# A change to a kernel

A Trainium2 kernel in raw Bass. Each change is traced through the code before it is run; then its result is given, and at the end why.

## The inputs

From the reference program:

~~~python
D_MODEL = 1024
BATCH = 1
SEQ = 512
DEPTH = 2
HEAD_DIM = 64
N_HEADS = D_MODEL // HEAD_DIM
MOBA_HEADS = N_HEADS // 4
DIL_HEADS = N_HEADS - MOBA_HEADS
SB_HEAD_DIM = 128
SB_HEADS = D_MODEL // SB_HEAD_DIM
MOBA_BLOCK = 256
MOBA_TOPK = 3
DILATED_PAIRS = ((128, 1), (512, 4), (2048, 16))
Q_BLOCK = 128
SB_GROUP_BLOCKS = 8
SB_CUM = 64
FFN_DIM = ((8 * D_MODEL // 3 + 127) // 128) * 128
CONV_WIDTH = 3
ROPE_THETA = 10000.0
LN_EPS = 1e-5
N_EVEN = (DEPTH + 1) // 2
N_ODD = DEPTH // 2
DEEPNORM_ALPHA = (2 * DEPTH) ** 0.25
DEEPNORM_BETA = (8 * DEPTH) ** -0.25
kernel_name = "hybrid_moba_dilated_stickbreak_convffn"
_drawn_inputs = setup_inputs
def setup_inputs(seed: int = 0) -> dict:
    key = jax.random.key(seed)
    ks = jax.random.split(key, 20)
    D, F = D_MODEL, FFN_DIM
    sd = D ** -0.5
    def qkv_weight(k0, n):
        a, b, c = jax.random.split(k0, 3)
        wq = jax.random.normal(a, (n, D, D), jnp.float32) * sd
        wk = jax.random.normal(b, (n, D, D), jnp.float32) * sd
        wv = jax.random.normal(c, (n, D, D), jnp.float32) * sd * DEEPNORM_BETA
        return jnp.concatenate([wq, wk, wv], axis=-1)
    return {
        "x": jax.random.normal(ks[0], (BATCH, SEQ, D), jnp.float32),
        "w_qkv_ab": qkv_weight(ks[1], N_EVEN),
        "w_o_ab": jax.random.normal(ks[2], (N_EVEN, D, D), jnp.float32) * sd * DEEPNORM_BETA,
        "w_qkv_c": qkv_weight(ks[3], N_ODD),
        "w_o_c": jax.random.normal(ks[4], (N_ODD, D, D), jnp.float32) * sd * DEEPNORM_BETA,
        "ln_mix_g": 1.0 + 0.02 * jax.random.normal(ks[5], (DEPTH, D), jnp.float32),
        "ln_mix_b": 0.02 * jax.random.normal(ks[6], (DEPTH, D), jnp.float32),
        "w_up": jax.random.normal(ks[7], (DEPTH, D, 2 * F), jnp.float32) * sd * DEEPNORM_BETA,
        "conv_w": jax.random.normal(ks[8], (DEPTH, CONV_WIDTH, 2 * F), jnp.float32) * CONV_WIDTH ** -0.5,
        "conv_b": 0.01 * jax.random.normal(ks[9], (DEPTH, 2 * F), jnp.float32),
        "w_down": jax.random.normal(ks[10], (DEPTH, F, D), jnp.float32) * F ** -0.5 * DEEPNORM_BETA,
        "ln_ffn_g": 1.0 + 0.02 * jax.random.normal(ks[11], (DEPTH, D), jnp.float32),
        "ln_ffn_b": 0.02 * jax.random.normal(ks[12], (DEPTH, D), jnp.float32),
    }
def setup_inputs(seed=0):
    import zlib
    import numpy as np
    out = dict(_drawn_inputs(seed))
    spreads = {}
    factors = {'conv_b': 29.443}
    for name, (base, spread) in spreads.items():
        noise = np.random.default_rng([zlib.crc32(name.encode()), seed]).standard_normal(out[name].shape)
        drawn = base * np.exp(spread * noise) if base else spread * noise
        out[name] = __import__('jax').numpy.asarray(drawn.astype(out[name].dtype))
    for name, factor in factors.items():
        out[name] = (out[name] * factor).astype(out[name].dtype)
    return out
~~~

## The kernel

This version passes the check below. Parts that the changes do not touch are left out, as marked.

~~~python
from contextlib import ExitStack
from itertools import chain
import concourse.bass as bass
from concourse import mybir
F32 = mybir.dt.float32
F32R = mybir.dt.float32r
ACT = mybir.ActivationFunctionType
ALU = mybir.AluOpType
P = 128
S, D, DEPTH = 512, 1024, 2
F = ((8 * D // 3 + 127) // 128) * 128
KD = D // P
KF = F // P
NT = S // P
# ... lines 15 to 18 left out
SB_SCALE = 128 ** -0.5
MOBA_SCALE = 64 ** -0.5
FORBID = 1e30
UNIT = D
N_V, N_QK, N_O, N_UP, N_DN = KD // 2, NPOS, KD // 2, KF, KF // 2
AT_V = 1
AT_QK = N_V
# ... lines 26 to 34 left out
FIRST = 2
# ... lines 36 to 44 left out
def build(nc, x_in, w_stream, ident_in, rope_in, mask_in, tri_in, conv_in, ln_in, out):
    ctx = ExitStack()
    with ctx:
        def sb(name, shape, dt=F32, stack=ctx):
            return stack.enter_context(nc.sbuf_tensor(name, shape, dt))
        def sem(name):
            return ctx.enter_context(nc.semaphore(name))
        bank = [ctx.enter_context(nc.psum_tensor(f"bank{b}", [P, 512], F32)) for b in range(8)]
# ... lines 53 to 69 left out
        ident = sb("ident", [P, P])
# ... lines 71 to 73 left out
        with ExitStack() as st:
            v_all = sb("v_all", [P, NT, D], stack=st)
            v_pos = [sb(f"v_pos{s}", [P, NT, P], stack=st) for s in range(2)]
            probs_t = [sb(f"probs_t{h}", [P, NT, S], stack=st) for h in range(2)]
            qa = [sb(f"qa{s}", [P, S], stack=st) for s in range(2)]
            ka = [sb(f"ka{s}", [P, S], stack=st) for s in range(2)]
            probs = [[sb(f"probs{h}{s}", [P, S], stack=st) for s in range(2)] for h in range(2)]
            with ExitStack() as ev:
                rope = sb("rope", [P, 2, S], stack=ev)
                masks = sb("masks", [P, 2, S], stack=ev)
                qc = sb("qc", [P, S], stack=ev)
                qs = sb("qs", [P, S], stack=ev)
                kc = sb("kc", [P, S], stack=ev)
# ... lines 87 to 114 left out
        w_used = sem("w_used")
        x_full = [sem(f"x_full{t}") for t in range(NT)]
# ... lines 117 to 130 left out
        class Phase:
            def __init__(self, tag, names):
                self.by = {n: sem(f"{tag}_{n}") for n in names.split()}
            def __getitem__(self, n):
                return self.by[n]
        N_LAST = Phase("n", "scaled shifted")
# ... lines 137 to 161 left out
        def _(sp):
# ... lines 163 to 185 left out
            def swaps(i):
                swap(qs, qc, A[0]["q_cp"], A[0]["q_sw"], i)
                swap(ks, kc, A[0]["k_cp"], A[0]["k_sw"], i)
            ahead = AT_QK + 3
# ... lines 190 to 201 left out
            for t in range(NT - 1):
# ... lines 203 to 207 left out
            for g in range(2):
                part = slice(g * HALF, (g + 1) * HALF)
                sp.wait_ge(N[-1]["xn"], 2 + g)
                sp.dma_start(out[(NT - 1) * P:NT * P, part], x[:, NT - 1, part]).then_inc(out_done, 16)
            sp.wait_ge(out_done, 16 * (NT + 1))
        @block.gpsimd
        def _(pool):
            def rest(c, it=0):
                s = c % 2
                for u in range(2):
                    pool.wait_ge(hi_ready, 2 * (whole(c) + 2 * it) + u + 1)
                    part = slice(u * UNIT, (u + 1) * UNIT)
                    pool.tensor_tensor(w_lo[slot(c)][:, part], w_raw[s][:, part],
                                       w_hi[slot(c)][:, part].bitcast(F32), ALU.subtract).then_inc(lo_ready, 1)
            def rotate_q(slot, i):
                a = A[0]
                pool.wait_ge(a["q_sw"], 32 * (i + 1))
                for n, (t, tab) in enumerate(((qc, 0), (qs, 1))):
                    pool.tensor_tensor(t[:, :], t[:, :], rope[:, tab, :], ALU.mult).then_inc(a["q_m"], 1)
                pool.wait_ge(a["q_m"], 2 * i + 2)
                pool.tensor_tensor(qa[slot][:, :], qc[:, :], qs[:, :], ALU.add).then_inc(a["q_ok"], 1)
                pool.wait_ge(a["q_ok"], i + 1)
            for l in range(DEPTH):
                b = l * PER_LAYER
                for c in range(AT_QK + 2):
                    rest(b + c)
                    if l == 0 and c == 1:
                        pool.wait_ge(even_full, 32)
# ... lines 236 to 248 stand in the diff
                position(6, 0, True)
                position(7, 0, False)
                rest(b + AT_O + 2)
                rest(b + AT_O + 3)
                rest(b + AT_UP)
                rest(b + AT_UP + 1)
                w, u = W[l], U[l]
                def token_sum(j):
                    pool.wait_ge(T[2 * l + 1]["lo"], 2 * j + 2)
                    pool.tensor_tensor(x_raw[:, j, :, :], xt_hi[:, :, j * P:(j + 1) * P].bitcast(F32),
                                       xt_lo[:, :, j * P:(j + 1) * P].bitcast(F32), ALU.add).then_inc(w["x"], 1)
                def t_rest(row, j, seen):
                    part = slice(j * P, (j + 1) * P)
# ... lines 262 to 274 left out
                pool.wait_ge(N[2 * l]["xn"], NT)
# ... lines 276 to 291 left out
                rest(b + AT_DN)
                gate(KF - 1)
                for c in range(b + AT_DN + 1, b + PER_LAYER):
                    rest(c)
# ... lines 296 to 299 left out
        def _(act):
            def heads(c, it=0, used=True):
                act.wait_ge(raw_full[c % 2], filled(c, it))
                if used:
                    act.wait_ge(w_used, c + 2 * it - 1)
                act.activation(w_hi[slot(c)][:, :], w_raw[c % 2][:, :], ACT.Copy).then_inc(hi_ready, 2)
# ... lines 306 to 308 left out
            def xt_heads(i, t):
                act.wait_ge(T[i]["mm"], t + 1)
                for g in range(2):
                    act.activation(xt_hi[:, 4 * g:4 * g + 4, t * P:(t + 1) * P],
                                   bank[2 * t + g][:, :].rearrange("p (k q) -> p k q", k=4),
                                   ACT.Copy).then_inc(T[i]["hi"], 1)
            def norm_stats(i, t):
# ... lines 316 to 320 left out
                act.activation(stat[:, t, 4:5], stat[:, t, 3:4], ACT.Ln, bias=eps[:, 0:1],
                               scale=4.0 / D).then_inc(n["lv"], 1)
                act.wait_ge(n["lv"], t + 1)
                act.activation(stat[:, t, 5:6], stat[:, t, 4:5], ACT.Exp, scale=-0.5).then_inc(n["y0"], 1)
            def values(l):
                for t in range(NT):
                    if t < NT - 1:
                        act.wait_ge(V[l]["rows"], t + 1)
                    else:
                        act.wait_ge(w_used, l * PER_LAYER + AT_QK + 1)
                    act.activation(v_all[:, t, 0:HALF], bank[2 * t][:, :], ACT.Copy).then_inc(V[l]["act"], 1)
            def turn_out(a, j, g, dense):
                act.wait_ge(a["t_mm"], g + 1)
                act.activation(probs_t[0][:, 0:j + 1, j * P:(j + 1) * P],
                               bank[turn_bank(j, dense)][:, 0:(j + 1) * P].rearrange("p (k q) -> p k q", q=P),
                               ACT.Copy).then_inc(a["tev_a"], 1)
            def out_heads(a, i, slot):
                act.wait_ge(a["pv"], i + 1)
                act.activation(a_hi[:, bass.ds(i, 1), :],
                               bank[6 + slot][:, :].rearrange("p (a q) -> p a q", a=1),
                               ACT.Copy).then_inc(a["ot_hi"], 1)
            def even_body(b, c, it, dense, before):
                a = A[0]
                i = c + 2 * it
                def exps(qi):
                    L = (qi + 1) * P
                    for h in range(2):
                        act.wait_ge(a["s_rd"], 8 * i + 2 * qi + h + 1)
                        e, m = probs[h][qi % 2][:, 0:L], sm[:, h, qi % 2, :]
                        act.activation(e, e, ACT.Exp, bias=m[:, 0:1], scale=-1.0,
                                       accum_out=m[:, 1:2]).then_inc(a["ex"], 1)
                def divide(qi):
# ... lines 353 to 380 stand in the diff
                def soft_part(j):
                    g, L = 4 * i + j, (j + 1) * P
                    e = soft[j % 2][:, 0:L]
                    act.wait_ge(a["zm"], g + 1)
                    act.activation(e, bank[2 + j % 2][:, 0:L], ACT.Abs).then_inc(a["ab"], 1)
                    act.wait_ge(a["ab"], g + 1)
                    act.activation(e, e, ACT.Exp, scale=-1.0).then_inc(a["e1"], 1)
                    act.wait_ge(a["e1"], g + 1)
                    act.activation(e, e, ACT.Ln, bias=1.0).then_inc(a["ln"], 1)
                def weight_part(j):
                    g, L = 4 * i + j, (j + 1) * P
                    act.wait_ge(a["rr"], g + 1)
                    act.activation(probs[0][j % 2][:, 0:L], probs[0][j % 2][:, 0:L], ACT.Exp).then_inc(a["p_ok"], 1)
# ... lines 394 to 396 left out
                heads(b + AT_QK + c + 2, it)
                if before:
                    out_heads(a, i - 1, (c - 1) % 2)
                weight_part(1)
                soft_part(2)
                turn_out(a, 1, 4 * i + 1, dense)
                if dense:
                    act.wait_ge(a["q_mm"], i + 2)
                    act.activation(qa[(c + 1) % 2][:, :], bank[0][:, :], ACT.Copy,
                                   scale=SB_SCALE).then_inc(a["q_ok"], 1)
                soft_part(3)
                weight_part(2)
                if dense:
                    act.wait_ge(w_used, b + AT_QK + i + 2)
                    act.activation(ka[(c + 1) % 2][:, :], bank[1][:, :], ACT.Copy).then_inc(a["k_ok"], 1)
                weight_part(3)
                turn_out(a, 3, 4 * i + 3, dense)
            act.dma_start(ident[:, :], ident_in).then_inc(ident_full, 16)
            act.preload_act_table_set("natural_log_exp_and_others")
            act.wait_ge(first_full, 16)
            act.activation(w_hi[0][:, 0:UNIT], w_raw[0][:, 0:UNIT], ACT.Copy).then_inc(hi_ready, 1)
# ... lines 418 to 423 left out
            heads(1, used=False)
            act.dma_start(conv[:, :], conv_in).then_inc(conv_full, 16)
            load_gain(0)
            for l in range(DEPTH):
                b = l * PER_LAYER
                if l == 0:
                    a = A[0]
                    act.wait_ge(a["q_mm"], 1)
                    act.activation(qc[:, :], bank[0][:, :], ACT.Copy, scale=-MOBA_SCALE).then_inc(a["q_cp"], 1)
                    act.wait_ge(w_used, b + 1)
                    act.activation(kc[:, :], bank[1][:, :], ACT.Copy).then_inc(a["k_cp"], 1)
                    body = even_body
                else:
                    a = A[1]
                    act.wait_ge(a["q_mm"], 1)
                    act.activation(qa[0][:, :], bank[0][:, :], ACT.Copy, scale=SB_SCALE).then_inc(a["q_ok"], 1)
                    act.wait_ge(w_used, b + 1)
                    act.activation(ka[0][:, :], bank[1][:, :], ACT.Copy).then_inc(a["k_ok"], 1)
                    act.dma_start(tri[:, :], tri_in).then_inc(tri_full, 16)
                    body = odd_body
# ... lines 444 to 449 stand in the diff
                    body(b, 2, it, True, True)
                body(b, 7, 0, False, True)
                out_heads(A[l], 7, 1)
                for c in range(2):
                    heads(b + AT_O + 2 + c)
                heads(b + AT_UP, used=False)
                w, u = W[l], U[l]
                for i, after in ((2 * l, b + AT_O + 4), (2 * l + 1, b + PER_LAYER)):
                    if i % 2:
                        def chunk_heads(c, it=0, used=True):
                            j = c + 2 * it
                            act.wait_ge(*U[l].at("h", 2 * j + 2))
                            if used:
                                act.wait_ge(w_used, b + AT_DN + j - 1)
                            act.activation(a_hi[:, 2 * (c % 2):2 * (c % 2) + 2, :],
                                           h_all[:, bass.ds(2 * j, 2), :], ACT.Copy).then_inc(DN[l]["a_hi"], 1)
                        def gate_in(f, par):
                            act.activation(cg[par][:, :], bank[2 * par][:, :], ACT.Identity,
                                           bias=tap(l, f, 3), scale=tap(l, f, 2)).then_inc(u["cg"], 1)
                        def value_in(f, par):
                            act.activation(cv[par][:, :], bank[2 * par + 1][:, :], ACT.Identity,
                                           bias=tap(l, f + KF, 3),
                                           scale=tap(l, f + KF, 2)).then_inc(u["cv"], 1)
# ... lines 473 to 475 left out
                        def t_head(row, j, src, seen):
                            act.wait_ge(*w.at("ts", seen))
                            act.activation(t_hi[:, row, :, j * P:(j + 1) * P], src, ACT.Copy).then_inc(w["th"], 1)
                        def w_head(e, src):
                            s, part = operand(l, e)
                            act.activation(w_hi[s][:, part], src, ACT.Copy).then_inc(w["hi"], 1)
                        def freed(m, e):
                            if e == SUM_4:
                                act.wait_ge(w_used, b + AT_UP + FIRST + m)
                            else:
                                act.wait_ge(*w.at("p", 6 * (m - 1) + e + 1))
                        def keep_first(n, again=True):
# ... lines 488 to 490 left out
                            act.activation(for_gates[:, 0, :], bank[4][:, 0:TOK], ACT.Copy).then_inc(w["cp"], 1)
# ... lines 492 to 498 left out
                        def up_body(c, it, first=False, again=True):
                            m, par = c + 2 * it, c % 2
                            raw, q_s = w_raw[(b + AT_UP + FIRST + c) % 2], qs_raw[par]
                            if not first:
                                keep_first(m - 1, again)
                                freed(m, W11)
                            if not first:
                                act.wait_ge(raw_full[(b + AT_UP + FIRST + c) % 2], filled(b + AT_UP + FIRST + c, it))
                                w_head(W11, raw[:, 0:Q])
                            if first:
# ... lines 509 to 511 left out
                            act.activation(bank[6][:, :], raw[:, 0:Q], ACT.Copy).then_inc(w["a6"], 1)
                            act.wait_ge(*w.at("qs", 2 * m + 1))
                            if not first:
# ... lines 515 to 522 left out
                            if first:
                                act.wait_ge(*u.at("g_mm", 2))
                                gate_in(1, 1)
                                act.wait_ge(w_used, b + AT_UP + 2)
# ... lines 527 to 541 left out
                        for j in range(2):
                            act.wait_ge(T[i]["lo"], 2 * j + 5)
                            act.activation(t_raw[:, T3, :, j * P:(j + 1) * P],
                                           bank[4 + 2 * j][:, :].rearrange("p (k q) -> p k q", k=4),
                                           ACT.Copy).then_inc(w["tc"], 1)
# ... lines 547 to 555 left out
                        act.wait_ge(w_used, b + AT_UP + 1)
# ... lines 557 to 567 left out
                        for g in range(2):
                            act.wait_ge(*w.at("p", 6 * last + 2 * g + 2))
                            part = slice(g * UNIT, (g + 1) * UNIT)
                            act.activation(w_hi[slot(down_first)][:, part], w_raw[down_first % 2][:, part],
                                           ACT.Copy).then_inc(hi_ready, 1)
                            chunk_heads(g, used=False)
                        value_combined(last, 1)
                        act.wait_ge(w_used, down_first)
# ... lines 576 to 589 left out
                    if i == 2 * DEPTH - 1:
                        def scaled(t):
                            act.wait_ge(N[i]["nt"], 2 * t + 2)
                            act.wait_ge(N[i]["mulg"], t + 1)
                            act.activation(x[:, t, :], product(i, t), ACT.Copy,
                                           scale=stat[:, t, 8:9]).then_inc(N_LAST["scaled"], 1)
# ... lines 596 to 601 left out
                    else:
# ... lines 603 to 607 left out
                        act.wait_ge(w_used, after - 1)
# ... lines 609 to 611 left out
                        if i % 2 == 0:
                            act.preload_act_table(ACT.Silu)
                            first = after + FIRST
                            s, part = operand(l, W11)
                            act.wait_ge(raw_full[first % 2], filled(first, 0))
                            act.wait_ge(w_used, after)
                            act.activation(w_hi[s][:, part], w_raw[first % 2][:, 0:Q], ACT.Copy).then_inc(w["hi"], 1)
                        xt_heads(i + 1, 3)
                        if i % 2:
                            act.wait_ge(N[i]["xn"], NT)
                            load_gain(i + 1)
        @block.vector
        def _(dve):
# ... lines 625 to 631 left out
            def norm_sum(i, t, halves=(0, 1)):
                n = N[i]
                for g in halves:
                    if t < NT - 1 or g == 0 and i == 2 * DEPTH - 1:
                        dve.wait_ge(n["rows"], t + 1)
                    else:
                        dve.wait_ge(w_used, i // 2 * PER_LAYER + (PER_LAYER if i % 2 else AT_UP))
# ... lines 639 to 670 left out
            def norm_out(i, t, parts=(slice(0, D),)):
# ... lines 672 to 699 left out
            def norm_last(i):
                for t in range(NT - 1):
# ... lines 702 to 711 left out
                norm_out(i, 3, (slice(0, HALF), slice(HALF, D)))
            def rope_k_cos(a, s, i):
                dve.wait_ge(a["k_cp"], i + 1)
                dve.tensor_tensor(ka[s][:, :], kc[:, :], rope[:, 0, :], ALU.mult).then_inc(a["k_m"], 1)
            def rope_k_sin(a, s, i):
# ... lines 717 to 719 left out
                dve.tensor_tensor(ka[s][:, :], ka[s][:, :], ks[:, :], ALU.add).then_inc(a["k_ok"], 1)
            def turn_out(a, j, h, b, g):
                dve.wait_ge(a["t_mm"], g + 1)
                dve.tensor_copy(probs_t[h][:, 0:j + 1, j * P:(j + 1) * P],
                                bank[b][:, 0:(j + 1) * P].rearrange("p (k q) -> p k q", q=P))\
                    .then_inc(a["tev_v"], 1)
            def out_rests(a, i, par):
                dve.wait_ge(a["ot_hi"], i + 1)
                dve.tensor_tensor(a_lo[:, bass.ds(i, 1), :],
                                  bank[6 + par][:, :].rearrange("p (a q) -> p a q", a=1),
                                  a_hi[:, bass.ds(i, 1), :].bitcast(F32), ALU.subtract).then_inc(a["ot_lo"], 1)
# ... lines 731 to 741 stand in the diff
                    g, L = 8 * i + 2 * qi, (qi + 1) * P
                    for h in range(2):
                        dve.wait_ge(a["ex"], g + h + 1)
                        dve.reciprocal(sm[:, h, qi % 2, 2:3], sm[:, h, qi % 2, 1:2]).then_inc(a["rc"], 1)
# ... lines 746 to 762 stand in the diff
                    dve.wait_ge(a["s_mm"], 4 * i + j + 1)
                    z = bank[2 + j % 2][:, j * P:(j + 1) * P]
                    dve.tensor_tensor(z, z, tri[:, :], ALU.add).then_inc(a["zm"], 1)
                def break_stick(j):
                    g, L = 4 * i + j, (j + 1) * P
                    z, e, r = bank[2 + j % 2][:, 0:L], soft[j % 2], probs[0][j % 2]
                    dve.wait_ge(a["ln"], g + 1)
                    dve.scalar_tensor_tensor(out=e[:, 0:L], in0=z, scalar=0.0, in1=e[:, 0:L],
                                             op0=ALU.max, op1=ALU.add).then_inc(a["sp"], 1)
                    dve.wait_ge(a["sp"], g + 1)
                    back = e[:, L - 1::-1]
                    dve.tensor_tensor_scan(r[:, L - 1::-1], back, back, 0.0, ALU.add,
                                           ALU.max).then_inc(a["sc"], 1)
                    dve.wait_ge(a["sc"], g + 1)
                    dve.tensor_tensor(r[:, 0:L], z, r[:, 0:L], ALU.subtract).then_inc(a["rr"], 1)
# ... lines 778 to 781 left out
                turn_out(a, 0, 0, 4, 4 * i)
                mask_diagonal(2)
                if before:
                    out_rests(a, i - 1, (c - 1) % 2)
# ... lines 786 to 788 left out
                turn_out(a, 2, 0, 4, 4 * i + 2)
# ... lines 790 to 799 left out
            for l in range(DEPTH):
# ... lines 801 to 809 left out
                for t in range(NT):
                    if t < NT - 1:
                        dve.wait_ge(V[l]["rows"], t + 1)
                    else:
                        dve.wait_ge(w_used, l * PER_LAYER + AT_QK + 1)
# ... lines 815 to 820 left out
                out_rests(A[l], 7, 1)
# ... lines 822 to 861 left out
                def gates_combined(n, par):
                    dve.wait_ge(w_used, b + AT_UP + FIRST + n + 1)
# ... lines 864 to 950 left out
        def _(pe):
            def turn_x(i, t):
# ... lines 953 to 956 left out
                for k in range(KD):
                    mm = pe.transpose(bank[2 * t + k // 4][:, (k % 4) * P:(k % 4 + 1) * P],
                                      x[:, t, k * P:(k + 1) * P], ident[:, :])
                mm.then_inc(T[i]["mm"], 1)
            def row_tiles(steps, a, first_chunk, last, rows, visits, before=None, partial=False):
                for v, (t, m, *gs) in enumerate(visits):
                    gs = gs or (0, 1)
                    if before:
                        before(t, m, gs[0])
                    c, it, at = steps[m]
                    s = slot(c)
                    opens = m not in [n for _, n, *_ in visits[:v]]
                    frees = m not in [n for _, n, *_ in visits[v + 1:]] and not partial
                    for u in range(2):
# ... lines 971 to 974 left out
                        first = first_chunk and m == 0 and u == 0
                        end = last and m == len(steps) - 1 and u == 1
                        for n, (lhs, w) in enumerate(((hi, w_hi), (hi, w_lo), (lo, w_hi))):
                            for g in gs:
                                mm = pe.matmul(bank[2 * t + g][:, :], lhs,
                                               w[s][:, u * UNIT + g * HALF:u * UNIT + (g + 1) * HALF],
                                               start=first and n == 0, stop=end and n == 2)
                                if (u, n, g) == (1, 2, gs[-1]):
                                    if frees:
                                        mm.then_inc(w_used, 1)
                                    elif end:
                                        mm.then_inc(rows, 1)
                                yield mm
            one_step = [(t, 0) for t in range(NT)]
            last_two = [(0, 0), (1, 0), (0, 1), (1, 1), (2, 0), (2, 1), (3, 0), (3, 1)]
            last_four = last_two[:6] + [(3, 0, 0), (3, 1, 0), (3, 0, 1), (3, 1, 1)]
            def row_steps(*args, **kw):
                for _ in row_tiles(*args, **kw):
                    pass
            def col_unit(c, it, u, out_bank, tile_done, half=None, part=slice(None)):
                s = slot(c)
                tok = slice(0, S) if half is None else slice(half * S // 2, (half + 1) * S // 2)
                todo = []
                for k in range(KD):
                    at = slice(u * UNIT + k * P, u * UNIT + (k + 1) * P)
                    todo += [(w_hi[s][:, at], xt_hi[:, k, tok]), (w_hi[s][:, at], xt_lo[:, k, tok]),
                             (w_lo[s][:, at], xt_hi[:, k, tok])]
                for n, (w, m) in list(enumerate(todo))[part]:
                    if n == 0:
                        pe.wait_ge(lo_ready, 2 * (whole(c) + 2 * it) + u + 1)
                    mm = pe.matmul(out_bank[:, tok], w, m, start=n == 0, stop=n == len(todo) - 1)
                    if n == len(todo) - 1 and half != 0:
                        mm.then_inc(w_used if u else tile_done, 1)
                    yield mm
            def first_columns(c, bank0, signal, i, meanwhile):
                for half in range(2):
                    pe.wait_ge(T[i]["lo"], 4 * half + 3)
                    for unit in range(2):
                        for n, _ in enumerate(col_unit(c, 0, unit, bank[bank0 + unit], signal, half)):
# ... lines 1014 to 1022 left out
                        meanwhile(1)
            def project_early(a, l, b, c, it):
                pe.wait_ge(a["q_ok" if l else "q_cp"], c + 2 * it)
                yield from col_unit(b + AT_QK + c, it, 0, bank[0], a["q_mm"], part=slice(0, EARLY[l]))
            def project(a, l, b, c, it):
                yield from col_unit(b + AT_QK + c, it, 0, bank[0], a["q_mm"], part=slice(EARLY[l], None))
                yield from col_unit(b + AT_QK + c, it, 1, bank[1], None)
            def even_position(b, c, it, dense, early=False, filler=(), first=False):
                a, i = A[0], c + 2 * it
                par = c % 2
# ... lines 1033 to 1090 stand in the diff
                a, i = A[1], c + 2 * it
                par = c % 2
                more = chain(project(a, 1, b, c + 1, it) if dense else (), filler)
                if early:
                    more = chain(more, project_early(a, 1, b, c + 2, it))
                share = (10, 11, 15, 8, 2) if dense else (11, 11, 13, 9, 4)
                def fill(n):
                    for _ in range(n):
                        next(more, None)
                def scores(j, p=par):
                    pe.matmul(bank[2 + j % 2][:, 0:(j + 1) * P], qa[p][:, j * P:(j + 1) * P],
                              ka[p][:, 0:(j + 1) * P], start=True, stop=True).then_inc(a["s_mm"], 1)
                def turn(j):
                    pe.wait_ge(a["p_ok"], 4 * i + j + 1)
                    if j >= 2 and dense:
                        pe.wait_ge(a["tev_v"] if j % 2 == 0 else a["tev_a"], 2 * i + j // 2)
                    if j >= 1 and not dense:
                        pe.wait_ge(a["tev_a"] if j % 2 == 0 else a["tev_v"], 2 * i + (j - 1) // 2 + 1)
                    for k in range(j + 1):
                        mm = pe.transpose(bank[turn_bank(j, dense)][:, k * P:(k + 1) * P],
                                          probs[0][j % 2][:, k * P:(k + 1) * P], ident[:, :])
                    mm.then_inc(a["t_mm"], 1)
                def weigh(*tiles):
                    if tiles[0] == 0:
                        pe.wait_ge(a["v_pos"], i + 1)
                    for qi in tiles:
                        pe.wait_ge(a["tev_a"] if qi % 2 else a["tev_v"], 2 * i + qi // 2 + 1)
                        for k in range(qi + 1):
                            mm = pe.matmul(bank[6 + par][:, qi * P:(qi + 1) * P], v_pos[par][:, k, :],
                                           probs_t[0][:, k, qi * P:(qi + 1) * P],
                                           start=k == 0, stop=k == qi)
                    if qi == NT - 1:
                        mm.then_inc(a["pv"], 1)
                if first:
                    pe.wait_ge(a["q_ok"], i + 1)
                    pe.wait_ge(a["k_ok"], i + 1)
                    scores(0)
                    scores(1)
                for j in range(NT):
                    fill(share[j])
                    if j == 3:
                        weigh(0, 1)
                    turn(j)
                    if j + 2 < NT:
                        scores(j + 2)
                weigh(2)
                if dense:
                    pe.wait_ge(a["q_ok"], i + 2)
                    pe.wait_ge(a["k_ok"], i + 2)
                    scores(0, 1 - par)
                    scores(1, 1 - par)
                fill(share[NT])
                weigh(3)
                for _ in more:
                    pass
            positions = (even_position, odd_position)
            def keep_warm(n):
                for _ in range(n):
# ... lines 1149 to 1155 left out
            for l in range(DEPTH):
                b = l * PER_LAYER
                def turning(i):
                    def before(t, n, g):
                        if t == NT - 1:
                            turn_x(i, n)
                    return before
                def first_v(t, *_):
                    if t >= 2:
                        pe.wait_ge(T[2 * l]["lo"], 2 * t + 2)
                    if t == 0:
                        if l == 0:
                            pe.wait_ge(A[l]["q_cp"], 1)
                            pe.wait_ge(A[l]["k_cp"], 1)
                        else:
                            pe.wait_ge(A[l]["q_ok"], 1)
                            pe.wait_ge(A[l]["k_ok"], 1)
                v_first = row_tiles([(b + AT_V, 0, 0)], (xt_hi, xt_lo), True, False, None,
                                    one_step[1:] + one_step[:1], first_v)
                def v_meanwhile(_):
                    for _ in range(12):
                        next(v_first)
                first_columns(b, 0, A[l]["q_mm"], 2 * l, v_meanwhile)
                for _ in v_first:
# ... lines 1180 to 1183 left out
                pe.wait_ge(V[l]["act"], NT)
                pe.wait_ge(V[l]["dve"], NT)
                for _ in project_early(A[l], l, b, 1, 0):
                    pass
                out_steps = [(b + AT_O + c, 0, 2 * c) for c in range(N_O)]
                def bank_free(t, n, g):
                    a = A[l]
                    if (t, g) == (0, 0) and l == 0:
                        pe.wait_ge(a["q_cp"], NPOS)
                    if t == 3:
                        pe.wait_ge(a["ot_lo"], NPOS - 1 + g)
                def outputs(visits, partial):
                    return row_tiles(out_steps[:2], (a_hi, a_lo), True, False, None, visits, bank_free, partial)
                if l == 0:
                    beside = [(0, 0, 0)], [(0, 0, 1), (3, 0, 0), (0, 1), (3, 1, 0)]
                    rest = [(1, 0), (2, 0), (3, 0, 1), (1, 1), (2, 1), (3, 1, 1)]
                else:
                    beside = [], [(0, 0), (2, 0, 1), (3, 0, 0), (0, 1), (2, 1, 1), (3, 1, 0)]
                    rest = [(1, 0), (2, 0, 0), (3, 0, 1), (1, 1), (2, 1, 0), (3, 1, 1)]
                position = positions[l]
                position(b, 0, 0, True, True, first=True)
                with pe.Fori(0, 2) as it:
                    position(b, 1, it, True, True)
                    position(b, 2, it, True, True)
                position(b, 5, 0, True, True)
                position(b, 6, 0, True, filler=outputs(beside[0], True))
                position(b, 7, 0, False, filler=outputs(beside[1], True))
                for _ in outputs(rest, False):
# ... lines 1212 to 1215 left out
                low, high = slice(0, 4), slice(4, 8)
                left, right = slice(0, TOK), slice(TOK, S)
# ... lines 1218 to 1221 left out
                def product(e, tokens, out):
                    s, part = operand(l, e)
                    for k in range(4):
                        at = slice(part.start + k * P, part.start + (k + 1) * P)
                        for v, (lhs, rhs) in enumerate(((w_hi, tokens[0]), (w_hi, tokens[1]), (w_lo, tokens[0]))):
                            mm = pe.matmul(out, lhs[s][:, at], rhs[:, k, :], start=(k, v) == (0, 0),
                                           stop=(k, v) == (3, 2))
                    mm.then_inc(w_used if e == SUM_4 else w["p"], 1)
                def up_body(c, it, first=False, again=True):
# ... lines 1231 to 1233 left out
                    if first:
# ... lines 1235 to 1239 left out
                    if first:
# ... lines 1241 to 1256 left out
                def up_half(half, unit):
                    for _ in col_unit(b + AT_UP + 1, 0, unit, bank[2 + unit], U[l]["g_mm"], half):
# ... lines 1259 to 1267 left out
                def down(pairs, first, last):
                    steps = [(b + AT_DN + c, it, 2 * (c % 2)) for c, it in pairs]
                    turn = turning(2 * l + 2) if last and l < DEPTH - 1 else None
# ... lines 1271 to 1312 left out
        for part in (qk[:1], v, qk[1:], o, up, w_down[l].reshape(KF, P, D)):
# ... lines 1314 to 1344 left out
~~~

## The check

Each version is built for the chip and then run in the instruction-level simulator with its race detector on. The run must end, and the outputs must be finite and agree with the reference within bounds. A version can fail by a data race, a semaphore race, a deadlock, NaN or inf, wrong values, a read of memory that it has not written, or a refusal by the build. The simulator fills memory that was never written with NaN and refuses most reads of bytes that still belong to an earlier tile.

## Change 1, to the kernel above

~~~diff
--- before.py
+++ after.py
@@ -236,13 +236,17 @@
                         rotate_q(0, 0)
                 for sname in ("act", "dve"):
                     pool.wait_ge(V[l][sname], NT)
+                if l == 0:
+                    rest(b + AT_QK + 2)
                 def position(j, it, dense):
                     pool.wait_ge(w_used, b + AT_QK + 2 * it + j + 1)
                     pool.tensor_copy(v_pos[j % 2][:, :, :], v_all[:, :, bass.ds((2 * it + j) * P, P)])\
                         .then_inc(A[l]["v_pos"], 1)
-                    rest(b + AT_QK + 2 + j, it)
                     if l == 0 and dense:
                         rotate_q((j + 1) % 2, 2 * it + j + 1)
+                        rest(b + AT_QK + 3 + j, it)
+                    if l:
+                        rest(b + AT_QK + 2 + j, it)
                 with pool.Fori(0, 3) as it:
                     position(0, it, True)
                     position(1, it, True)
@@ -353,28 +357,38 @@
                     e = probs[1][qi % 2][:, 0:(qi + 1) * P]
                     act.wait_ge(a["rc"], 8 * i + 2 * qi + 2)
                     act.activation(e, e, ACT.Copy, scale=sm[:, 1, qi % 2, 2:3]).then_inc(a["p_ok1"], 1)
-                def turned(qi):
-                    act.wait_ge(a["t_mm"], 4 * i + qi + 1)
-                    act.activation(probs_t[1][:, 0:qi + 1, qi * P:(qi + 1) * P],
-                                   bank[5][:, 0:(qi + 1) * P].rearrange("p (k q) -> p k q", q=P),
-                                   ACT.Copy).then_inc(a["tev_a"], 1)
-                for qi in range(NT):
-                    exps(qi)
-                    divide(qi)
-                    if qi == 0:
-                        if dense:
-                            act.wait_ge(a["q_mm"], i + 2)
-                            act.activation(qc[:, :], bank[0][:, :], ACT.Copy,
-                                           scale=-MOBA_SCALE).then_inc(a["q_cp"], 1)
-                        if before:
-                            out_heads(a, i - 1, (c - 1) % 2)
-                        heads(b + AT_QK + c + 2, it)
+                def turned(n):
+                    act.wait_ge(a["t_mm"], 3 * i + n + 1)
+                    if n == 0:
+                        act.activation(probs_t[1][:, 0, 0:2 * P], bank[5][:, 0:2 * P], ACT.Copy)
+                        act.activation(probs_t[1][:, 1, P:2 * P], bank[5][:, 2 * P:3 * P],
+                                       ACT.Copy).then_inc(a["tev_a"], 1)
                     else:
-                        turned(qi - 1)
-                    if qi == 2 and dense:
-                        act.wait_ge(w_used, b + AT_QK + i + 2)
-                        act.activation(kc[:, :], bank[1][:, :], ACT.Copy).then_inc(a["k_cp"], 1)
-                turned(NT - 1)
+                        act.activation(probs_t[1][:, 0:n + 2, (n + 1) * P:(n + 2) * P],
+                                       bank[5][:, 0:(n + 2) * P].rearrange("p (k q) -> p k q", q=P),
+                                       ACT.Copy).then_inc(a["tev_a"], 1)
+                exps(0)
+                exps(1)
+                divide(0)
+                divide(1)
+                if before:
+                    out_heads(a, i - 1, (c - 1) % 2)
+                if dense:
+                    act.wait_ge(a["q_mm"], i + 2)
+                    act.activation(qc[:, :], bank[0][:, :], ACT.Copy,
+                                   scale=-MOBA_SCALE).then_inc(a["q_cp"], 1)
+                turned(0)
+                exps(2)
+                divide(2)
+                if dense:
+                    act.wait_ge(w_used, b + AT_QK + i + 2)
+                    act.activation(kc[:, :], bank[1][:, :], ACT.Copy).then_inc(a["k_cp"], 1)
+                turned(1)
+                exps(3)
+                divide(3)
+                if dense:
+                    heads(b + AT_QK + c + 3, it)
+                turned(2)
             def odd_body(b, c, it, dense, before):
                 a = A[1]
                 i = c + 2 * it
@@ -444,6 +458,8 @@
                 for c in range(2, AT_QK + 2):
                     heads(b + c)
                 values(l)
+                if l == 0:
+                    heads(b + AT_QK + 2)
                 body(b, 0, 0, True, False)
                 with act.Fori(0, 3) as it:
                     body(b, 1, it, True, True)
@@ -731,11 +747,12 @@
             def even_body(c, it, dense, before, kind):
                 a, i = A[0], c + 2 * it
                 def bounds(qi):
-                    L = (qi + 1) * P
-                    dve.wait_ge(a["s_mm"], 4 * i + qi + 1)
+                    L, at = (qi + 1) * P, P if qi == 1 else 0
+                    if qi != 1:
+                        dve.wait_ge(a["s_mm"], 3 * i + max(qi, 1))
                     for h in range(2):
                         dve.memset(sm[:, h, qi % 2, 3:4], 0.0)
-                        dve.tensor_tensor_reduce(probs[h][qi % 2][:, 0:L], bank[2 + h][:, 0:L],
+                        dve.tensor_tensor_reduce(probs[h][qi % 2][:, 0:L], bank[2 + h][:, at:at + L],
                                                  masks[:, kind, S - L:S], 1.0, 3e38, ALU.add, ALU.min,
                                                  sm[:, h, qi % 2, 0:1]).then_inc(a["s_rd"], 1)
                 def divide(qi):
@@ -746,17 +763,32 @@
                     dve.wait_ge(a["rc"], g + 1)
                     dve.tensor_scalar(probs[0][qi % 2][:, 0:L], probs[0][qi % 2][:, 0:L],
                                       sm[:, 0, qi % 2, 2:3], None, ALU.mult).then_inc(a["p_ok"], 1)
-                for qi in range(NT):
-                    bounds(qi)
-                    divide(qi)
-                    if qi:
-                        turn_out(a, qi - 1, 0, 4, 4 * i + qi - 1)
-                    if qi == 0 and before:
-                        out_rests(a, i - 1, (c - 1) % 2)
+                def turned(n):
+                    dve.wait_ge(a["t_mm"], 3 * i + n + 1)
+                    if n == 0:
+                        dve.tensor_copy(probs_t[0][:, 0, 0:2 * P], bank[4][:, 0:2 * P])
+                        dve.tensor_copy(probs_t[0][:, 1, P:2 * P], bank[4][:, 2 * P:3 * P]).then_inc(a["tev_v"], 1)
+                    else:
+                        dve.tensor_copy(probs_t[0][:, 0:n + 2, (n + 1) * P:(n + 2) * P],
+                                        bank[4][:, 0:(n + 2) * P].rearrange("p (k q) -> p k q", q=P))\
+                            .then_inc(a["tev_v"], 1)
+                bounds(0)
+                bounds(1)
+                divide(0)
+                divide(1)
+                turned(0)
+                bounds(2)
+                divide(2)
+                if before:
+                    out_rests(a, i - 1, (c - 1) % 2)
                 if dense:
                     rope_k_cos(a, (c + 1) % 2, i + 1)
+                turned(1)
+                bounds(3)
+                if dense:
                     rope_k_sin(a, (c + 1) % 2, i + 1)
-                turn_out(a, NT - 1, 0, 4, 4 * i + NT - 1)
+                divide(3)
+                turned(2)
             def odd_body(c, it, dense, before, kind):
                 a, i = A[1], c + 2 * it
                 def mask_diagonal(j):
@@ -1033,58 +1065,64 @@
                 more = chain(project(a, 0, b, c + 1, it) if dense else (), filler)
                 if early:
                     more = chain(more, project_early(a, 0, b, c + 2, it))
-                share = (8, 8, 9, 9, 9, 3) if early else (8, 8, 8, 3, 3) if dense else (3, 5, 7, 7, 6)
+                share = (15, 13, 12, 6) if early else (9, 9, 7, 5) if dense else (8, 9, 8, 5)
                 def fill(n):
-                    for _ in range(share[n] if n < len(share) else 0):
+                    for _ in range(share[n]):
                         next(more, None)
-                def scores(qi):
-                    for k in range(qi + 1):
+                def scores(*tiles, p=par):
+                    for qi in tiles:
+                        at = P if qi == 1 else 0
+                        for k in range(qi + 1):
+                            for h in range(2):
+                                part = slice(64 * h, 64 * h + 64)
+                                mm = pe.matmul(bank[2 + h][:, at + k * P:at + (k + 1) * P],
+                                               qa[p][part, qi * P:(qi + 1) * P],
+                                               ka[p][part, k * P:(k + 1) * P], start=True, stop=True)
+                    mm.then_inc(a["s_mm"], 1)
+                def turn(n, *tiles):
+                    pe.wait_ge(a["p_ok"], 4 * i + tiles[-1] + 1)
+                    pe.wait_ge(a["p_ok1"], 4 * i + tiles[-1] + 1)
+                    if n:
+                        pe.wait_ge(a["tev_v"], 3 * i + n)
+                        pe.wait_ge(a["tev_a"], 3 * i + n)
+                    for h in range(2):
+                        blocks = [(k, qi) for k in range(tiles[-1] + 1) for qi in tiles if k <= qi]
+                        for m, (k, qi) in enumerate(blocks):
+                            mm = pe.transpose(bank[4 + h][:, m * P:(m + 1) * P],
+                                              probs[h][qi % 2][:, k * P:(k + 1) * P], ident[:, :])
+                    mm.then_inc(a["t_mm"], 1)
+                def weigh(*tiles):
+                    if tiles[0] == 0:
+                        pe.wait_ge(a["v_pos"], i + 1)
+                    pe.wait_ge(a["tev_v"], 3 * i + max(tiles[-1], 1))
+                    pe.wait_ge(a["tev_a"], 3 * i + max(tiles[-1], 1))
+                    for k in range(tiles[-1] + 1):
+                        q = slice(max(k, tiles[0]) * P, (tiles[-1] + 1) * P)
                         for h in range(2):
                             part = slice(64 * h, 64 * h + 64)
-                            mm = pe.matmul(bank[2 + h][:, k * P:(k + 1) * P],
-                                           qa[par][part, qi * P:(qi + 1) * P],
-                                           ka[par][part, k * P:(k + 1) * P], start=True, stop=True)
-                    mm.then_inc(a["s_mm"], 1)
-                def turn(qi):
-                    pe.wait_ge(a["p_ok"], 4 * i + qi + 1)
-                    pe.wait_ge(a["p_ok1"], 4 * i + qi + 1)
-                    if qi:
-                        pe.wait_ge(a["tev_v"], 4 * i + qi)
-                        pe.wait_ge(a["tev_a"], 4 * i + qi)
-                    for h in range(2):
-                        for k in range(qi + 1):
-                            mm = pe.transpose(bank[4 + h][:, k * P:(k + 1) * P],
-                                              probs[h][qi % 2][:, k * P:(k + 1) * P], ident[:, :])
-                    mm.then_inc(a["t_mm"], 1)
-                def weigh(qi):
-                    if qi == 0:
-                        pe.wait_ge(a["v_pos"], i + 1)
-                    pe.wait_ge(a["tev_v"], 4 * i + qi + 1)
-                    pe.wait_ge(a["tev_a"], 4 * i + qi + 1)
-                    for k in range(qi + 1):
-                        for h in range(2):
-                            part = slice(64 * h, 64 * h + 64)
-                            mm = pe.matmul(bank[6 + par][part, qi * P:(qi + 1) * P],
-                                           v_pos[par][:, k, part],
-                                           probs_t[h][:, k, qi * P:(qi + 1) * P],
-                                           start=k == 0, stop=k == qi)
-                    if qi == NT - 1:
+                            mm = pe.matmul(bank[6 + par][part, q], v_pos[par][:, k, part], probs_t[h][:, k, q],
+                                           start=k == 0, stop=k == tiles[-1])
+                    if tiles[-1] == NT - 1:
                         mm.then_inc(a["pv"], 1)
-                pe.wait_ge(a["q_ok"], i + 1)
-                pe.wait_ge(a["k_ok"], i + 1)
-                scores(0)
+                if first:
+                    pe.wait_ge(a["q_ok"], i + 1)
+                    pe.wait_ge(a["k_ok"], i + 1)
+                    scores(0, 1)
                 fill(0)
-                for qi in range(NT):
-                    if qi >= 2:
-                        weigh(qi - 2)
-                    if qi + 1 < NT:
-                        pe.wait_ge(a["s_rd"], 8 * i + 2 * qi + 2)
-                        scores(qi + 1)
-                    fill(qi + 1)
-                    turn(qi)
-                weigh(NT - 2)
-                fill(NT + 1)
-                weigh(NT - 1)
+                turn(0, 0, 1)
+                scores(2)
+                fill(1)
+                turn(1, 2)
+                scores(3)
+                weigh(0, 1)
+                fill(2)
+                turn(2, 3)
+                fill(3)
+                weigh(2, 3)
+                if dense:
+                    pe.wait_ge(a["q_ok"], i + 2)
+                    pe.wait_ge(a["k_ok"], i + 2)
+                    scores(0, 1, p=1 - par)
                 for _ in more:
                     pass
             def odd_position(b, c, it, dense, early=False, filler=(), first=False):
~~~

### Trace

1. The hunks in order.
 - Pool: `rest(b + AT_QK + 2)` for layer 0 moves ahead of the positions; inside `position`, `rotate_q` then `rest(b + AT_QK + 3 + j, it)` if dense. Touches `w_lo`, `lo_ready`, `q_ok`.
 - Scalar `even_body`: new order, three `turned(n)` per position, `heads(... c + 3)` at the end. Touches `probs_t[1]`, bank 5, `tev_a`, `qc`, `kc`.
 - Scalar layer loop: `heads(b + AT_QK + 2)` after `values(l)`.
 - Vector `bounds`: tile 1 reads columns from P; `s_mm` counts three per position.
 - Vector `even_body` order: `turned(n)`, and `out_rests` moved after `divide(2)`. Touches bank 4, `probs_t[0]`, `tev_v`, `ot_lo`.
 - Tensor `even_position`: new `share`, joint tiles, next position's scores issued early, `s_rd` waits gone.

2. Weights. Does each chunk still get its heads and rests once? With AT_QK = 4, Scalar gives chunk 6 first, then `c + 3` for i = 0..6: chunks 7..13. Pool gives 6, then 7..13 at positions 0..6, and resumes with `rest(b + AT_O + 2)` = 14. The two lists match. `heads` for chunk 7 waits `w_used` 6, the same value that the `kc` copy at i = 0 waited for (4 + 0 + 2). The load queue is left out; in the old code the load for chunk 7 + i had to precede the swap of position i + 2, so nothing later than what position i supplies is needed.

3. Scores. `scores(0, 1)` writes columns 0:P for tile 0 and P:3P for tile 1 in banks 2 and 3. `bounds(1)` reads `at:at + L` = P:3P. Waits are 3i+1, 3i+2 and 3i+3 against one increment per call. Does the removed `s_rd` wait leave bank 2 open? `turn(0, 0, 1)` waits `p_ok` 4i+2, raised by Vector's `divide(1)`, which follows `bounds(1)` on a strict FIFO queue; `scores(2)` comes after that. `turn(1, 2)` waits 4i+3 before `scores(3)`, and `turn(2, 3)` waits 4i+4 before the next position's scores. That ordering covers the bank.

4. Transposes. Blocks for tiles (0, 1) are (0,0), (0,1), (1,1) at columns 0, P, 2P. `turned(0)` copies 0:2P to row 0 and 2P:3P to row 1, columns P:2P. Those agree. `probs[h][0]` is overwritten by `bounds(2)` only after `turned(0)` saw `t_mm` 3i+1, so the transposes have read it. Banks 4 and 5 are reused only after `tev_v` and `tev_a` 3i+n.

5. Weighing. `weigh(0, 1)`: k = 0 starts columns 0:2P, k = 1 adds to P:2P. `weigh(2, 3)`: k = 0 starts 2P:4P, k = 1 and 2 add, k = 3 adds to 3P:4P. Does the second start damage the first group? It clears bits, not data, and the first group has ended; the Trainium skill's PSUM page gives this per bank and quadrant, and the two heads occupy different quadrants. The sums stand.

6. Can projection filler block Scalar? `project_early` and `project` together supply the `q_mm` and `w_used` that Scalar awaits before `turned(0)` and `turned(1)`. For early positions, fills 15 + 13 + 12 = 40; for position 6, 9 + 9 + 7 = 25. The need is 48 minus `EARLY[0]`, and that constant is left out. Undecided from the printed lines, so no verdict rests on it.

7. Moved `out_rests`. Who waits for `ot_lo`? `bank_free`: `if t == 3: pe.wait_ge(a["ot_lo"], NPOS - 1 + g)`. With NPOS = 8, bank 6 (g = 0) asks for 7. Each body i adds one via `out_rests(a, i - 1, ...)` when `before`; i = 0 adds none. After body 6 the count is 6, and the seventh increment is inside body 7.

8. When does the Tensor queue reach that wait? Position 7 is `position(b, 7, 0, False, filler=outputs(beside[1], True))`, and `beside[1]` is `[(0, 0, 1), (3, 0, 0), (0, 1), (3, 1, 0)]`. Visit (0, 0, 1) has gs = [1]: 2 values of u, 3 of n, 1 of g, hence 6 yields. The seventh `next` enters visit (3, 0, 0) and calls `before(3, 0, 0)`, issuing the wait for `ot_lo` 7. Position 7 is not dense, so `share` is (8, 9, 8, 5), and `more` holds only the filler. `fill(0)` pulls 8 items, so the wait is issued inside `fill(0)`, ahead of `turn(0, 0, 1)`.

9. Can Vector supply the seventh count first? Its body 7 runs `bounds(0)`, `bounds(1)`, `divide(0)`, `divide(1)`, `turned(0)`, `bounds(2)`, `divide(2)`, then `out_rests`. `turned(0)` waits `t_mm` 3·7+1 = 22. The 22nd increment is the last transpose of `turn(0, 0, 1)` at position 7, behind the blocked wait on Tensor's queue. `bounds(2)` additionally needs `scores(2)`, also behind it. So Tensor waits for `ot_lo` 7 and Vector for `t_mm` 22: a cycle.

10. Would the old version show the same cycle? Its fills 3 + 5 = 8 also reached the wait before `turn(0)`, but Vector then ran `out_rests` right after `divide(0)` at qi = 0, which needed only `scores(0)` and Scalar's exponentials. Scalar's `out_heads(6)` came without `turn(0)` too. The old order had no cycle; moving `out_rests` past `turned(0)` creates it.

11. Could an omitted line relieve it? The lines omitted within `row_tiles` come before the printed matmul loop; the yield is printed and its count is six. A wait there would only block sooner. The Vector calls' left-out lines cannot raise `ot_lo` earlier than the printed body places it, since the final `out_rests(A[l], 7, 1)` follows the bodies.

12. Weighing: the scores, transposes, sums and weight counts hold. The cycle at layer 0, position 7 depends on no timing, since each queue stops at its own wait. Position 6's filler count remains unknown, and if it failed it would also stop the run. The forecast is a deadlock.

Verdict before the run: it deadlocks (chance of passing: 4 in 100).

### Result

The version deadlocked.

~~~text
DeadlockException: Deadlock detected!
simulate(): machine quiescent with 41 timeline(s) still parked — deadlock:
  core 0 I-139: parked on SemWait { wait: SyncWait { sync_type: semaphore, id: 104, ant_name: Some("lo_ready"), wait_mode: sem_ge_imm, wait_value: Some(30), wait_reg: None }, receive_overhead_ns: 0 }
  core 0 I-1498: parked on SemWait { wait: SyncWait { sync_type: semaphore, id: 131, ant_name: Some("a0_t_mm"), wait_mode: sem_ge_imm, wait_value: Some(22), wait_reg: None }, receive_overhead_ns: 8 }
[cut]
~~~

## Trying a fix

Steps 7 to 9 found this fault. The line parked on `a0_t_mm` for 22 is `turned(0)` at position 7, ahead of the seventh `ot_lo`. The other line's `lo_ready` 30 is likely a load waiting for chunk 14's rests, a consequence of the same stop.

~~~diff
--- before.py
+++ after.py
@@ -777,9 +777,9 @@
                 divide(0)
                 divide(1)
+                if before:
+                    out_rests(a, i - 1, (c - 1) % 2)
                 turned(0)
                 bounds(2)
                 divide(2)
-                if before:
-                    out_rests(a, i - 1, (c - 1) % 2)
                 if dense:
                     rope_k_cos(a, (c + 1) % 2, i + 1)
~~~

`out_rests` then needs only `ot_hi` 7, which Scalar's `out_heads` gives before its own `turned(0)`, after position 6's `pv`. `ot_lo` 7 therefore no longer depends on `t_mm` 22. No count changes, and the bank is read earlier than before, so its next writer stays ordered. The rest of position 7, the left-out constants and any race first exposed after this stop remain the risk; the printed orders checked hold. Chance of passing: 88 in 100.

The patched version passed the check.

The patched version passed, which confirms the cure in the simulator's check; it was not run on a chip. The patch gives up the change's place for `out_rests` behind `divide(2)`: Vector's `turned(0)` now also follows `ot_hi`. Fewer than seven pulls in `fill(0)` of position 7 would also put the wait behind `turn(0, 0, 1)` and `scores(2)`, which was not tried. Reading `lo_ready` 30 as a load's wait is a guess at left-out lines. The printed line for `t_mm` 22 names no engine, and Scalar's `turned(0)` waits for the same count as Vector's; either queue stops there in the same cycle.

## Why change 1 failed

The rule, from the code, is that a wait may not precede on its queue the work its signal needs. Before the change, `out_rests` stood right after `divide(0)` at `qi == 0`, ahead of the first `turn_out`, so the signal needed no transpose of its own position.

By the Trainium skill's page on debugging hangs, unsatisfiable semaphore waits hang a kernel, so a chip would hang (not run).

The trace in hindsight. The forecast of a deadlock was right, by the real cause. Steps 7 to 9 decided it, and recounted they agree with the code. The message bears out the wait for `t_mm` 22; Tensor's wait for `ot_lo` 7 is not among its printed lines and comes from the count of pulls.

Step 6 left position 6 open because `EARLY` is not printed. The run settles that for this version: a wait for `t_mm` 22 belongs to position 7, and that wait is reached only after position 6 has issued the next scores. Step 10 names what protected the old kernel, and the patched version restores it: `out_rests` again stands before the first wait on a transpose of its position.

To carry over. When a step that raises a signal, such as `out_rests`, moves behind another wait, or the wait for its signal moves earlier, recount the other queue, filler generators included: find at which pull a hidden wait is issued, and check that nothing the signal now depends on is queued behind it.
